# A change to a kernel

A Trainium2 kernel in Tile for eight cores. Each change is traced through the code before it is run; then its result is given, and at the end why.

## The inputs

From the reference program:

~~~python
D_MODEL = 1024
BATCH = 1
SEQ = 1024
DEPTH = 1
MIX_WIDTH = D_MODEL
CONV_WIDTH = MIX_WIDTH // 2
CONV_GROUPS = 8
CONV_K = 3
RET_WIDTH = MIX_WIDTH - CONV_WIDTH
RET_HEADS = 4
RET_HEAD_DIM = RET_WIDTH // RET_HEADS
RET_CHUNK = 128
ROPE_BASE = 10000.0
D_FF = 4 * D_MODEL
NORM_EPS = 1e-6
IN_COLS = 3 * CONV_WIDTH + 4 * RET_WIDTH
kernel_name = "hymba_conv_retention_hybrid"
_drawn_inputs = setup_float32
def setup_float32(seed: int = 0) -> dict:
    key = jax.random.key(0)
    ks = jax.random.split(key, 11)
    f32 = jnp.float32
    x = jax.random.normal(ks[0], (BATCH, SEQ, D_MODEL), f32)
    norm1_g = 1.0 + 0.05 * jax.random.normal(ks[1], (D_MODEL,), f32)
    w_in = jax.random.normal(ks[2], (D_MODEL, IN_COLS), f32) * D_MODEL ** -0.5
    conv_w = jax.random.normal(ks[3], (CONV_K, CONV_WIDTH), f32) * CONV_K ** -0.5
    conv_norm_g = 1.0 + 0.05 * jax.random.normal(ks[4], (CONV_WIDTH,), f32)
    ret_norm_g = 1.0 + 0.05 * jax.random.normal(ks[5], (RET_WIDTH,), f32)
    w_out = jax.random.normal(ks[6], (MIX_WIDTH, D_MODEL), f32) * MIX_WIDTH ** -0.5
    norm2_g = 1.0 + 0.05 * jax.random.normal(ks[7], (D_MODEL,), f32)
    w_up = jax.random.normal(ks[8], (D_MODEL, D_FF), f32) * D_MODEL ** -0.5
    w_down = jax.random.normal(ks[9], (D_FF, D_MODEL), f32) * D_FF ** -0.5
    final_norm_g = 1.0 + 0.05 * jax.random.normal(ks[10], (D_MODEL,), f32)
    return {"x": x, "norm1_g": norm1_g, "w_in": w_in, "conv_w": conv_w,
            "conv_norm_g": conv_norm_g, "ret_norm_g": ret_norm_g, "w_out": w_out,
            "norm2_g": norm2_g, "w_up": w_up, "w_down": w_down,
            "final_norm_g": final_norm_g}
def setup_float32(seed=0):
    import zlib
    import numpy as np
    out = dict(_drawn_inputs(seed))
    spreads = {}
    factors = {'ret_norm_g': 3.195, 'conv_norm_g': 2.812}
    for name, (base, spread) in spreads.items():
        noise = np.random.default_rng([zlib.crc32(name.encode()), seed]).standard_normal(out[name].shape)
        drawn = base * np.exp(spread * noise) if base else spread * noise
        out[name] = __import__('jax').numpy.asarray(drawn.astype(out[name].dtype))
    for name, factor in factors.items():
        out[name] = (out[name] * factor).astype(out[name].dtype)
    return out
def setup_inputs():
    return {k: jnp.asarray(v).astype(jnp.bfloat16) for k, v in setup_float32(0).items()}
~~~

## The kernel

This version passes the check below.

~~~python
import numpy as np
import ml_dtypes
from concourse import mybir, bass
from concourse.libnrt import PhysicalAddress, get_dma_mask_from_physical, logical_to_physical_core_id
from concourse.kernels.custom_comms.operand import DstId, remote_transfer
BF = mybir.dt.bfloat16
F32 = mybir.dt.float32
AF = mybir.ActivationFunctionType
ALU = mybir.AluOpType
ET = mybir.EngineType
EPS = 1e-6
def input_shard_spec():
    return {
        "x": (None, "hbm", None),
        "w_up": (None, "hbm"),
        "w_down": (None, "hbm"),
        "final_norm_g": ("hbm",),
    }
def _tables():
    bf = lambda a: np.ascontiguousarray(a.astype(np.float32)).astype(ml_dtypes.bfloat16)
    ident = np.eye(128)
    swap = np.zeros((128, 128))
    for j in range(128):
        swap[(j + 64) % 128, j] = 1.0
    ones = np.full((128, 128), 1.0 / 128)
    blk = np.kron(np.eye(2), np.full((64, 64), 1.0 / 64))
    cst = bf(np.concatenate([ident, swap, ones, blk], axis=1))
    inv = 1.0 / (10000.0 ** (np.arange(64) / 64.0))
    cs = np.zeros((2, 128, 1024))
    for half in range(2):
        ang = inv[:, None] * (np.arange(512) + 512 * half)[None, :]
        cs[half, :, :512] = np.concatenate([np.cos(ang)] * 2, axis=0)
        cs[half, :, 512:] = np.concatenate([-np.sin(ang), np.sin(ang)], axis=0)
    dec = np.zeros((4, 128, 640))
    zeta = np.zeros((4, 128, 5), np.float32)
    r = np.arange(512)
    for h in range(4):
        lg = np.log(1.0 - 2.0 ** (-5.0 - h))
        f = r[None, :128] - np.arange(128)[:, None]
        dec[h, :, :128] = np.where(f >= 0, np.exp(lg * np.maximum(f, 0)), 0.0) * 128 ** -0.5
        dec[h, :, 128:] = np.exp(lg * (r - 511.0))[None, :]
        zeta[h, :, :4] = (np.exp(lg * (511.0 - r)) * 128 ** -0.5).reshape(4, 128).T
        zeta[h, :, 4] = np.exp(lg * 512.0)
    return cst, bf(cs.reshape(256, 1024)), bf(dec.reshape(512, 640)), zeta.reshape(512, 5)
def _phys(lg, arm):
    return logical_to_physical_core_id(lg, arm.node_id_4, trn_type="TRN2")
def _engines(arm, targets):
    base = arm.logical % 128 - arm.logical % 8
    me = arm.pa.phys
    phs = [_phys(base + t, arm) for t in targets]
    legal = [get_dma_mask_from_physical(me, p) for p in phs]
    per = 16 // len(targets)
    order = sorted(range(len(targets)), key=lambda i: bin(legal[i]).count("1"))
    taken, masks = 0, [0] * len(targets)
    narrow = 0
    for l in legal:
        if bin(l).count("1") < 16:
            narrow |= l
    for i in order:
        free = legal[i] & ~taken
        pick = [e for e in range(16) if free >> e & 1 and not narrow >> e & 1]
        pick += [e for e in range(16) if free >> e & 1 and narrow >> e & 1]
        if bin(legal[i]).count("1") < 16:
            pick = [e for e in range(16) if free >> e & 1]
        pick = pick[:per]
        masks[i] = sum(1 << e for e in pick)
        taken |= masks[i]
    return [(PhysicalAddress.from_phys(p), m) for p, m in zip(phs, masks)]
def _spread_engines(arm):
    me = arm.logical % 8
    base = arm.logical % 128 - me
    phs = [_phys(base + t, arm) for t in range(8)]
    legal = [get_dma_mask_from_physical(arm.pa.phys, p) for p in phs]
    far = 0xffff
    for l in legal:
        far &= l
    split = lambda m: [sum(1 << e for e in es) for es in zip(*[iter([e for e in range(16) if m >> e & 1])] * 2)]
    groups = {True: split(0xffff & ~far), False: split(far)}
    if any(len(g) != 4 for g in groups.values()):
        return _engines(arm, list(range(8)))
    masks = [groups[l == 0xffff][(t ^ me) % 4] for t, l in enumerate(legal)]
    if any(masks[a] & masks[b] for a in range(8) for b in range(a)):
        return _engines(arm, list(range(8)))
    return [(PhysicalAddress.from_phys(p), m) for p, m in zip(phs, masks)]
def _gather_masks(arm):
    base = arm.logical % 128 - arm.logical % 8
    return [get_dma_mask_from_physical(_phys(base + t, arm), _phys(base, arm)) for t in range(8)]
def _xfer(pa, mask, sem, src, dst):
    return remote_transfer(dst_ids=[DstId(rid=pa.rid, pnc=pa.pnc)], dma_engine_mask=mask,
                           remote_sem=sem.sem, src=src, dst=dst)
def kernel(tc, ins, outs):
    nc = tc.nc
    out = outs[0][0]
    x = ins["x"][0]
    cst_np, cs_np, dec_np, zeta_np = _tables()
    cst_d = nc.inline_tensor(cst_np, name="cst_d")
    cs_d = nc.inline_tensor(cs_np, name="cs_d")
    dec_d = nc.inline_tensor(dec_np, name="dec_d")
    zeta_d = nc.inline_tensor(zeta_np, name="zeta_d")
    PE, ACT, DVE, POOL, SP = nc.tensor, nc.scalar, nc.vector, nc.gpsimd, nc.sync
    SYNC = mybir.DependencyInfo(mybir.DependencyClass.Sync, mybir.DependencyReason.DATA)
    with tc.sbuf_pool(name="sb", bufs=1) as sb, tc.psum_pool(name="ps", bufs=8) as ps:
        def bank(name, dt=F32, w=512):
            return ps.tile([128, w], dt, name=name, tag="b")
        flow = []
        def bulk(out_, in_, depth=3, after=()):
            d = SP.dma_start(out=out_, in_=in_)
            if len(flow) >= depth:
                tc.add_manual_dep(d.ins, flow[-depth].ins.name, SYNC, reason="pace")
            for a in after:
                tc.add_manual_dep(d.ins, a.ins.name, SYNC, reason="pace")
            flow.append(d)
            return d
        xq = [sb.tile([128, 2, 1024], BF, name=f"xq{i}", tag="big4", bufs=4) for i in range(2)]
        xt = [xq[t // 2][:, t % 2, :] for t in range(4)]
        cst = sb.tile([128, 512], BF, name="cst")
        g1v = sb.tile([8, 128], BF, name="g1v")
        ACT.dma_start(out=g1v[:], in_=ins["norm1_g"][:].rearrange("(k p) -> k p", p=128))
        for t, q in enumerate((SP, SP, ACT, SP)):
            q.dma_start(out=xt[t], in_=x[128 * t:128 * t + 128, :])
        nc.scalar.preload_act_table_set("natural_log_exp_and_others")
        ident, swap, ones, blk = (cst[:, 128 * i:128 * i + 128] for i in range(4))
        sin = sb.tile([128, 128], BF, name="sin")
        halo = sb.tile([128, 2], BF, name="halo")
        YR = sb.tile([128, 8, 128], BF, name="YR")
        YC = sb.tile([128, 8, 128], BF, name="YC")
        xr = [sb.tile([128, 512], BF, name=f"xr{s}") for s in range(2)]
        u2P = sb.tile([128, 4, 256], BF, name="u2P")
        ss2P = sb.tile([128, 2], F32, name="ss2P")
        hP = [sb.tile([128, 4, 256], BF, name=f"hP{g}") for g in range(4)]
        PIECES = ((0, 0, 512), (1, 0, 256), (1, 256, 128), (1, 384, 128))
        gat = [sb.tile([128, 8, 257], F32, name="gat0"), sb.tile([128, 8, 259], F32, name="gat1")]
        SPAN = ((0, 257), (0, 129), (129, 193), (193, 259))
        SUM = (0, 0, 257, 258)
        warm = sb.tile([128, 512], BF, name="warm")
        DVE.memset(warm[:], 0.0)
        DVE.memset(cst[:, 0:128], 1.0)
        POOL.affine_select(out=cst[:, 0:128], in_=cst[:, 0:128], pattern=[[-1, 128]], compare_op=ALU.is_equal,
                           fill=0.0, base=0, channel_multiplier=1)
        DVE.memset(sin[:], 0.0)
        DVE.memset(halo[:], 0.0)
        eps = sb.tile([128, 1], F32, name="eps")
        DVE.memset(eps[:], EPS)
        pid = SP.partition_id()
        half = SP.snap(pid % 2, min_val=0, max_val=1)
        head = SP.snap(pid // 2, min_val=0, max_val=3)
        hc = SP.snap(head * 128, min_val=0, max_val=384)
        win = ins["w_in"][:].rearrange("(k p) c -> p k c", p=128)
        wz = {}
        wpair = {}
        def load_w(nm, j):
            if nm in "kv":
                wpair["q" if nm == "k" else "g"] = w2 = sb.tile([128, 2, 8, 128], BF, name="wz_" + nm, tag="big4", bufs=4)
                wz[nm] = w2[:, 0]
            elif nm in wpair:
                wz[nm] = wpair[nm][:, 1]
            else:
                wz[nm] = sb.tile([128, 8, 128], BF, name="wz_" + nm)[:]
            bulk(wz[nm], win[:, :, bass.ds(hc + j * 512, 128)], depth=4)
        vec = sb.tile([9, 128], BF, name="vec")
        cs = sb.tile([128, 1024], BF, name="cs")
        dec = sb.tile([128, 640], BF, name="dec")
        zeta = sb.tile([128, 5], F32, name="zeta")
        load_w("k", 4)
        load_w("q", 3)
        load_w("v", 5)
        SP.dma_start(out=cst[:, 128:512], in_=cst_d[:, 128:512])
        bulk(cs[:], cs_d[bass.ds(half * 128, 128), :], depth=4)
        SP.dma_start(out=zeta[:], in_=zeta_d[bass.ds(hc, 128), :])
        load_w("g", 6)
        bulk(dec[:], dec_d[bass.ds(hc, 128), :], depth=4)
        SP.dma_start(out=vec[0:4, :], in_=ins["norm2_g"][:].rearrange("(k p) -> k p", p=128)[bass.ds(half * 4, 4), :])
        SP.dma_start(out=vec[4:7, :], in_=ins["conv_w"][:, bass.ds(hc, 128)])
        SP.dma_start(out=vec[7:8, :], in_=ins["conv_norm_g"][:].rearrange("(a c) -> a c", a=1)[:, bass.ds(hc, 128)])
        SP.dma_start(out=vec[8:9, :], in_=ins["ret_norm_g"][:].rearrange("(a c) -> a c", a=1)[:, bass.ds(hc, 128)])
        load_w("cc", 1)
        load_w("ch", 2)
        load_w("cb", 0)
        wo = sb.tile([128, 8, 512], BF, name="wo")
        wov = ins["w_out"][:].rearrange("(k p) c -> p k c", p=128)
        for kk in (4, 0):
            bulk(wo[:, kk:kk + 4, :], wov[:, kk:kk + 4, bass.ds(half * 512, 512)], depth=2)
        gf = sb.tile([128, 512], BF, name="gf")
        with tc.collective(
            replica_groups=[list(range(8))], sems=15,
            shared_outs=[t[:] for t in (sin, halo, YR, YC, *xr, u2P, ss2P, *hP, *gat)],
        ) as cc:
            s_state, s_halo, s_yr, s_yc, s_x, s_u, s_ss = cc.sems[0:7]
            s_h, s_gat = cc.sems[7:11], cc.sems[11:15]
            def pair_send(src, dst, sem, first_only=False):
                for arm in tc.SwitchCoreId([ET.Pool], n=256):
                    me = arm.logical % 8
                    if first_only and me % 2:
                        cc.wait_inc(sem, 16, acquire=[dst])
                        continue
                    (pa, mask), = _engines(arm, [me ^ 1])
                    cc.remote_dma_fused([_xfer(pa, mask, sem, src, dst)])
                if not first_only:
                    cc.wait_inc(sem, 16, acquire=[dst])
            def spread(src, dst, sem):
                for arm in tc.SwitchCoreId([ET.Pool], n=256):
                    me = arm.logical % 8
                    cc.remote_dma_fused([
                        _xfer(pa, mask, sem, src[:, 128 * (t // 2):128 * (t // 2) + 128], dst[:, me, :])
                        for t, (pa, mask) in enumerate(_spread_engines(arm))])
                cc.wait_inc(sem, 16, acquire=[dst[:]])
            def rms_rstd(dst, ss, n, power=-0.5):
                t = sb.tile(list(ss.shape), F32, name="lnt", tag="lnt", bufs=4)
                ACT.activation(t[:], ss, AF.Ln, bias=eps[:], scale=1.0 / n)
                ACT.activation(dst, t[:], AF.Exp, scale=power)
            xT = sb.tile([128, 8, 512], BF, name="xT", tag="big8", bufs=1)
            ss1 = sb.tile([128, 4], F32, name="ss1")
            rs = sb.tile([128, 4], F32, name="rs")
            def square(t, eng):
                junk = sb.tile([128, 1024], BF, name="junk", tag="t2", bufs=4)
                if eng is ACT:
                    ACT.activation(junk[:], xt[t], AF.Square, accum_out=ss1[:, t:t + 1])
                else:
                    DVE.tensor_tensor_reduce(junk[:], xt[t], xt[t], 1.0, 0.0, ALU.mult, ALU.add, accum_out=ss1[:, t:t + 1])
            def z_rows(z, nm, c0, w):
                for k in range(8):
                    PE.matmul(z, lhsT=wz[nm][:, k, :], rhs=xT[:, k, c0:c0 + w], start=(k == 0), stop=(k == 7))
            def z_tile(nm):
                z = bank("z" + nm)
                z_rows(z[:], nm, 0, 512)
                return z
            def halves(nm, between):
                z = bank("z" + nm)
                z_rows(z[:, 0:256], nm, 0, 256)
                between()
                z_rows(z[:, 256:512], nm, 256, 256)
                return z
            def zcopy(z, nm):
                zb = sb.tile([128, 512], BF, name="zb" + nm, tag="zb", bufs=2)
                ACT.copy(zb[:], z[:])
                return zb
            def swapped(zb, nm):
                sw = bank("sw" + nm)
                PE.matmul(sw[:], lhsT=swap, rhs=zb[:], start=True, stop=True)
                return sw
            def rotate(zb, sw, nm, eng):
                a = sb.tile([128, 512], BF, name="ra" + nm)
                b = sb.tile([128, 512], BF, name="rb" + nm)
                rot = sb.tile([128, 512], BF, name="rr" + nm)
                eng.tensor_tensor(a[:], zb[:], csr[:, 0:512], ALU.mult)
                DVE.tensor_tensor(b[:], sw[:], csr[:, 512:1024], ALU.mult)
                DVE.tensor_tensor(rot[:], a[:], b[:], ALU.add)
                return rot
            def group_sq(src, nm, c0, w):
                sq = sb.tile([128, w], BF, name="sq" + nm, tag="sqg", bufs=3)
                ACT.activation(sq[:], src[:, c0:c0 + w], AF.Square)
                return sq
            def group_rstd(dst, sq, mat, nm, c0, w):
                ms = bank("ms" + nm)
                PE.matmul(ms[:, 0:w], lhsT=mat, rhs=sq[:], start=True, stop=True)
                l = sb.tile([128, w], F32, name="l" + nm, tag="lg", bufs=2)
                ACT.activation(l[:], ms[:, 0:w], AF.Ln, bias=eps[:])
                ACT.activation(dst[:, c0:c0 + w], l[:], AF.Exp, scale=-0.5)
            f32t = lambda nm: sb.tile([128, 512], F32, name=nm, tag="f", bufs=5)
            bft = lambda nm: sb.tile([128, 512], BF, name=nm)
            with tc.manual_schedule(engines={ET.PE, ET.DVE, ET.Activation}):
                wp = bank("wp")
                for i in range(5):
                    PE.matmul(wp[:], lhsT=warm[:, 0:128], rhs=warm[:], start=True, stop=True)
                square(0, ACT)
                for t in range(4):
                    n = 5
                    tp, tq = bank("tp", BF, 1024), bank("tq", BF, 1024)
                    for k in range(8):
                        PE.transpose((tp if k < n else tq)[:, 128 * k:128 * k + 128], xt[t][:, 128 * k:128 * k + 128], ident)
                    if t == 0:
                        gp = bank("gp", BF, 1024)
                        PE.transpose(gp[:, 0:8], g1v[:], cst[0:8, 0:8])
                        g1T = sb.tile([128, 8], F32, name="g1T")
                        DVE.tensor_copy(g1T[:], gp[:, 0:8])
                    tv = tp[:].rearrange("p (k r) -> p k r", k=8)
                    c = slice(128 * t, 128 * t + 128)
                    DVE.tensor_tensor(xT[:, 0:n, c], tv[:, 0:n, :], g1T[:, 0:n].rearrange("p (k a) -> p k a", a=1).broadcast_to([128, n, 128]), ALU.mult)
                    for k in range(n, 8):
                        ACT.activation(xT[:, k, c], tq[:, 128 * k:128 * k + 128], AF.Copy, scale=g1T[:, k:k + 1])
                square(1, ACT)
                square(2, DVE)
                square(3, DVE)
                rms_rstd(rs[:], ss1[:], 1024)
                rh = sb.tile([128, 4], BF, name="rh")
                rl0 = sb.tile([128, 4], BF, name="rl0")
                DVE.tensor_copy(rh[:], rs[:])
                DVE.tensor_tensor(rl0[:], rs[:], rh[:], ALU.subtract)
                zk = halves("k", lambda: None)
                zbk = zcopy(zk, "k")
                rsb = sb.tile([128, 512], F32, name="rsb")
                zq = z_tile("q")
                rbp = bank("rbp")
                for t in range(4):
                    for i, p in enumerate((rh, rl0)):
                        PE.matmul(rbp[:, 128 * t:128 * t + 128], lhsT=p[:, t:t + 1].broadcast_to([128, 128]), rhs=ident, start=(i == 0), stop=(i == 1))
                ACT.copy(rsb[:], rbp[:])
                csr = sb.tile([128, 1024], BF, name="csr", tag="t2", bufs=4)
                DVE.tensor_tensor(csr[:].rearrange("p (j r) -> p j r", j=2), cs[:].rearrange("p (j r) -> p j r", j=2),
                                  rsb[:].rearrange("p (j r) -> p j r", j=1).broadcast_to([128, 2, 512]), ALU.mult)
                zbq = zcopy(zq, "q")
                zv = bank("zv")
                for t in range(4):
                    for k in range(8):
                        PE.matmul(zv[:, 128 * t:128 * t + 128], lhsT=xT[:, k, 128 * t:128 * t + 128], rhs=wz["v"][:, k, :],
                                  start=(k == 0), stop=(k == 7))
                    if t == 1:
                        swk = swapped(zbk, "k")
                kr = rotate(zbk, swk, "k", DVE)
                swq = swapped(zbq, "q")
                qr = rotate(zbq, swq, "q", POOL)
                rsb2 = sb.tile([128, 512], F32, name="rsb2")
                POOL.tensor_tensor(rsb2[:], rsb[:], rsb[:], ALU.mult)
                v = sb.tile([128, 4, 128], BF, name="v")
                for t in range(4):
                    ACT.activation(v[:, t, :], zv[:, 128 * t:128 * t + 128], AF.Copy, scale=rs[:, t:t + 1])
                vps = bank("vps", BF, 1024)
                PE.transpose(vps[:, 0:9], vec[:], cst[0:9, 0:9])
                vt = sb.tile([128, 9], F32, name="vt")
                DVE.tensor_copy(vt[:], vps[:, 0:9])
                taps = sb.tile([128, 3, 128], BF, name="taps")
                for j in range(3):
                    ACT.activation(taps[:, j, :], ident, AF.Copy, scale=vt[:, 4 + j:5 + j])
                kz = sb.tile([128, 4, 128], BF, name="kz")
                def key_rows():
                    kt = bank("kt", BF, 1024)
                    for t in range(4):
                        PE.transpose(kt[:, 128 * t:128 * t + 128], kr[:, 128 * t:128 * t + 128], ident)
                    DVE.tensor_tensor(kz[:], kt[:, 0:512].rearrange("p (t d) -> p t d", t=4),
                                      zeta[:, 0:4].rearrange("p (t a) -> p t a", a=1).broadcast_to([128, 4, 128]), ALU.mult)
                zg = halves("g", key_rows)
                zgs, ga, ge, gl, gd = f32t("zgs"), f32t("ga"), f32t("ge"), f32t("gl"), f32t("gd")
                DVE.tensor_tensor(zgs[:], zg[:], rsb[:], ALU.mult)
                st = bank("st")
                for i in (3, 0, 1, 2):
                    for t in range(i + 1):
                        PE.matmul(st[:, 128 * i:128 * i + 128], lhsT=kz[:, t, :], rhs=v[:, t, :], start=(t == 0), stop=(t == i))
                sout = sb.tile([128, 128], BF, name="sout")
                ACT.activation(sout[:], st[:, 384:512], AF.Copy, scale=zeta[:, 4:5])
                sc_in = sb.tile([128, 3, 128], BF, name="sc_in")
                ACT.copy(sc_in[:].rearrange("p t e -> p (t e)"), st[:, 0:384])
                sc = bank("sc")
                for i in range(4):
                    PE.matmul(sc[:, 128 * i:128 * i + 128], lhsT=kr[:, 128 * i:128 * i + 128], rhs=qr[:, 128 * i:128 * i + 128], start=True, stop=True)
                sm = sb.tile([128, 4, 128], BF, name="sm")
                DVE.tensor_tensor(sm[:], sc[:].rearrange("p (t r) -> p t r", t=4),
                                  dec[:, 0:128].rearrange("p (a r) -> p a r", a=1).broadcast_to([128, 4, 128]), ALU.mult)
                qy = bft("qy")
                POOL.tensor_tensor(qy[:], qr[:], dec[:, 128:640], ALU.mult)
                pair_send(sout[:], sin[:], s_state, first_only=True)
                for arm in tc.SwitchCoreId([ET.Pool], n=256):
                    me = arm.logical % 8
                    targets = [me, me ^ 1]
                    cc.remote_dma_fused([
                        _xfer(pa, mask, s_x, xt[me // 2][:, 512 * (t % 2):512 * (t % 2) + 512], xr[me % 2][:])
                        for t, (pa, mask) in zip(targets, _engines(arm, targets))])
                cc.wait_inc(s_x, 16, acquire=[xr[0][:], xr[1][:]])
                ACT.activation(ga[:], zgs[:], AF.Abs)
                ACT.activation(ge[:], ga[:], AF.Exp, scale=-1.0)
                ACT.activation(gl[:], ge[:], AF.Ln, bias=1.0)
                zcc = z_tile("cc")
                ccb = sb.tile([128, 512], F32, name="ccb")
                DVE.tensor_tensor(ccb[:], zcc[:], rsb2[:], ALU.mult)
                DVE.scalar_tensor_tensor(gd[:], zgs[:], 0.0, gl[:], ALU.min, ALU.subtract)
                o = bank("o")
                PE.matmul(o[:], lhsT=sin[:], rhs=qy[:], start=True, stop=False)
                for i in range(4):
                    c = slice(128 * i, 128 * i + 128)
                    if i:
                        PE.matmul(o[:, c], lhsT=sc_in[:, i - 1, :], rhs=qy[:, c], start=False, stop=False)
                    PE.matmul(o[:, c], lhsT=v[:, i, :], rhs=sm[:, i, :], start=False, stop=(i == 3))
                sqr = group_sq(o, "r", 0, 512)
                gs = bft("gs")
                ACT.activation(gs[:], gd[:], AF.Exp)
                sg = bft("sg")
                rr = bft("rr")
                zch = bank("zch")
                u = sb.tile([128, 512], BF, name="u")
                uh = sb.tile([128, 2], BF, name="uh")
                z_rows(zch[:, 256:512], "ch", 256, 256)
                group_rstd(rr, sqr, ones, "r", 0, 512)
                zch2 = bank("zch2")
                z_rows(zch2[:, 0:256], "ch", 0, 256)
                DVE.tensor_tensor(u[:, 256:512], zch[:, 256:512], ccb[:, 256:512], ALU.mult)
                DVE.tensor_copy(uh[:], u[:, 510:512])
                pair_send(uh[:], halo[:], s_halo, first_only=True)
                DVE.tensor_tensor(sg[:], zgs[:], gs[:], ALU.mult)
                DVE.tensor_tensor(u[:, 0:256], zch2[:, 0:256], ccb[:, 0:256], ALU.mult)
                yr0, yr = bft("yr0"), bft("yr")
                DVE.scalar_tensor_tensor(yr0[:], o[:], vt[:, 8:9], rr[:], ALU.mult, ALU.mult)
                yr_i = DVE.tensor_tensor(yr[:], yr0[:], sg[:], ALU.mult)
                spread(yr, YR, s_yr)
                CB = ((0, 256), (256, 256))
                zcb = [bank(f"zcb{i}") for i in range(2)]
                z_rows(zcb[0][:, 0:128], "cb", 0, 128)
                cv, cvh = bank("cv"), bank("cvh")
                for j in (2, 1, 0):
                    PE.matmul(cv[:, 2:512], lhsT=taps[:, j, :], rhs=u[:, j:j + 510], start=(j == 2), stop=(j == 0))
                PE.matmul(cvh[:, 0:2], lhsT=taps[:, 2, :], rhs=u[:, 0:2], start=True, stop=False)
                PE.matmul(cvh[:, 0:2], lhsT=taps[:, 0, :], rhs=halo[:], start=False, stop=False)
                PE.matmul(cvh[:, 0:1], lhsT=taps[:, 1, :], rhs=halo[:, 1:2], start=False, stop=False)
                PE.matmul(cvh[:, 1:2], lhsT=taps[:, 1, :], rhs=u[:, 0:1], start=False, stop=True)
                cr = sb.tile([128, 512], F32, name="cr")
                DVE.tensor_tensor(cr[:, 2:512], cv[:, 2:512], rsb[:, 2:512], ALU.mult)
                DVE.tensor_tensor(cr[:, 0:2], cvh[:, 0:2], rsb[:, 0:2], ALU.mult)
                z_rows(zcb[0][:, 128:256], "cb", 128, 128)
                z_rows(zcb[1][:, 0:256], "cb", 256, 256)
                po = [bank(f"po{i}") for i in range(4)]
                pc = lambda c: po[c][:, 0:256]
                def residual(c):
                    for q in range(2):
                        PE.matmul(pc(c)[:, 128 * q:128 * q + 128], lhsT=xr[q][:, 128 * c:128 * c + 128], rhs=ident, start=(q == 0), stop=False)
                def out_ret(c):
                    for h in range(4):
                        PE.matmul(pc(c), lhsT=wo[:, 4 + h, 128 * c:128 * c + 128], rhs=YR[:, 2 * h:2 * h + 2, :], start=False, stop=False)
                yc0, rc, yc = bft("yc0"), bft("rc"), bft("yc")
                for i, (c0, w) in enumerate(CB):
                    DVE.tensor_tensor(yc0[:, c0:c0 + w], zcb[i][:, 0:w], cr[:, c0:c0 + w], ALU.mult)
                    sq = sb.tile([128, w], BF, name=f"sqc{i}")
                    DVE.tensor_tensor(sq[:], yc0[:, c0:c0 + w], yc0[:, c0:c0 + w], ALU.mult)
                    group_rstd(rc, sq, blk, f"c{i}", c0, w)
                    if i == 0:
                        for c in range(4):
                            residual(c)
                for c0, w in CB:
                    yc_i = DVE.scalar_tensor_tensor(yc[:, c0:c0 + w], yc0[:, c0:c0 + w], vt[:, 7:8], rc[:, c0:c0 + w], ALU.mult, ALU.mult)
                spread(yc, YC, s_yc)
                for c in range(4):
                    out_ret(c)
                hb = sb.tile([128, 4, 256], BF, name="hb")
                u2 = sb.tile([128, 4, 256], BF, name="u2")
                for c in range(4):
                    for h in range(4):
                        PE.matmul(pc(c), lhsT=wo[:, h, 128 * c:128 * c + 128], rhs=YC[:, 2 * h:2 * h + 2, :], start=False, stop=(h == 3))
                    DVE.tensor_scalar(u2[:, c, :], pc(c), vt[:, c:c + 1], None, ALU.mult)
                    ACT.copy(hb[:, c, :], pc(c))
            wu = [sb.tile([128, 8, 512], BF, name=f"wu{g}", tag="big8" if g == 3 else f"wu{g}", bufs=1) for g in range(4)]
            wuv = ins["w_up"][:].rearrange("(k p) c -> p k c", p=128)
            wdv = ins["w_down"][:].rearrange("(f p) c -> p f c", p=128)
            wd = [sb.tile([128, 4, 512], BF, name=f"wd{i}", tag="big4" if i >= 4 else f"wd{i}", bufs=4 if i >= 4 else 1) for i in range(8)]
            def load_up(g, own, after=()):
                if own:
                    bulk(wu[g][:, 0:4, :], wuv[:, bass.ds(half * 4, 4), 512 * g:512 * g + 512], depth=2, after=after)
                else:
                    bulk(wu[g][:, 4:8, :], wuv[:, bass.ds(4 - half * 4, 4), 512 * g:512 * g + 512], depth=2, after=after)
            def load_down(i, after=()):
                off = half * 16 + 4 * i if i < 4 else 16 - half * 16 + 4 * (i - 4)
                bulk(wd[i][:], wdv[:, bass.ds(off, 4), :], depth=2, after=after)
            load_up(0, True)
            load_up(1, True)
            load_up(0, False, after=(yc_i,))
            load_up(1, False)
            load_up(2, True)
            load_up(2, False)
            load_up(3, True)
            load_up(3, False)
            for i in range(8):
                load_down(i)
            bulk(gf[:], ins["final_norm_g"][:].rearrange("(a c) -> a c", a=1).broadcast_to([128, 512]))
            pair_send(u2[:], u2P[:], s_u)
            hO = [sb.tile([128, 4, 256], BF, name=f"hO{g}", tag="t2", bufs=4) for g in range(4)]
            pu = {}
            def up(b, ks):
                if b not in pu:
                    pu[b] = bank("pu")
                for j in range(2):
                    f = 256 * (b % 2) + 128 * j
                    for k in ks:
                        PE.matmul(pu[b][:, 256 * j:256 * j + 256], lhsT=wu[b // 2][:, k, f:f + 128],
                                  rhs=(u2 if k < 4 else u2P)[:, k % 4, :], start=(k == 0 and j == 0), stop=(k == 7 and j == 1))
            def relu2(b):
                rl = sb.tile([128, 512], BF, name="rl", tag="rl", bufs=3)
                ACT.activation(rl[:], pu[b][:], AF.Relu)
                j = 2 * (b % 2)
                DVE.tensor_tensor(hO[b // 2][:, j:j + 2, :].rearrange("p j r -> p (j r)"), rl[:], rl[:], ALU.mult)
                if b % 2:
                    pair_send(hO[b // 2][:], hP[b // 2][:], s_h[b // 2])
            for b in range(4):
                up(b, range(4))
            hT = bank("hT", BF, 1024)
            for s in range(2):
                for c in range(4):
                    PE.transpose(hT[:, 512 * s + 128 * c:512 * s + 128 * c + 128], hb[:, c, 128 * s:128 * s + 128], ident)
            for b in range(4):
                up(b, range(4, 8))
                relu2(b)
            hres = sb.tile([128, 1024], BF, name="hres")
            DVE.tensor_copy(hres[:], hT[:])
            ss2 = sb.tile([128, 2], F32, name="ss2")
            for s in range(2):
                junk2 = sb.tile([128, 512], BF, name="junk2", tag="junk", bufs=2)
                ACT.activation(junk2[:], hres[:, 512 * s:512 * s + 512], AF.Square, accum_out=ss2[:, s:s + 1])
            pair_send(ss2[:], ss2P[:], s_ss)
            tot2 = sb.tile([128, 2], F32, name="tot2")
            DVE.tensor_tensor(tot2[:], ss2[:], ss2P[:], ALU.add)
            r2 = sb.tile([128, 2], F32, name="r2")
            rms_rstd(r2[:], tot2[:], 1024, power=-1.0)
            for b in range(4, 8):
                up(b, range(8))
                relu2(b)
            fin = [ET.Pool, ET.SP, ET.Activation, ET.DVE]
            def down(i):
                s, c0, w = PIECES[i]
                pd = bank("pd")
                for f in range(8):
                    src = hO[f] if f < 4 else hP[f - 4]
                    for j in range(4):
                        PE.matmul(pd[:, 0:w], lhsT=src[:, j, 128 * s:128 * s + 128], rhs=wd[f][:, j, c0:c0 + w],
                                  start=(f == 0 and j == 0), stop=(f == 7 and j == 3))
                hf = sb.tile([128, w], F32, name=f"hf{i}")
                DVE.scalar_tensor_tensor(hf[:], pd[:, 0:w], r2[:, s:s + 1], hres[:, 512 * s + c0:512 * s + c0 + w], ALU.mult, ALU.add)
                fo = gat[s][:, 0, :]
                a, b = SPAN[i]
                junk3 = sb.tile([128, 512], BF, name="junk3", tag="junk", bufs=2)
                ACT.activation(junk3[:, 0:w], hf[:], AF.Square, accum_out=fo[:, SUM[i]:SUM[i] + 1])
                DVE.tensor_tensor(fo[:, 1 + c0 // 2:1 + (c0 + w) // 2].bitcast(BF), hf[:], gf[:, c0:c0 + w], ALU.mult)
                for arm in tc.SwitchCoreId([ET.Pool], n=256):
                    me = arm.logical % 8
                    masks = _gather_masks(arm)
                    if me == 0:
                        cc.wait_inc(s_gat[i], sum(bin(m).count("1") for m in masks[1:]), acquire=[gat[s][:, 1:8, a:b]])
                        continue
                    pa = PhysicalAddress.from_phys(_phys(arm.logical % 128 - me, arm))
                    cc.remote_dma_fused([_xfer(pa, masks[me], s_gat[i], fo[:, a:b], gat[s][:, me, a:b])])
            def finish(s, ids):
                for arm in tc.SwitchCoreId(fin, n=256):
                    if arm.logical % 8:
                        continue
                    t4 = sb.tile([128, 4], F32, name="t4", tag="t4", bufs=2)
                    by_core = gat[s][:].rearrange("p (r m) a -> p r m a", m=2)
                    DVE.tensor_tensor(t4[:], by_core[:, :, 0, 0], by_core[:, :, 1, 0], ALU.add)
                    if len(ids) > 1:
                        t4b = sb.tile([128, 4], F32, name="t4b")
                        DVE.tensor_reduce(t4b[:], by_core[:, :, :, 257:259], mybir.AxisListType.XY, ALU.add)
                        DVE.tensor_tensor(t4[:], t4[:], t4b[:], ALU.add)
                    r4 = sb.tile([128, 4], F32, name="r4", tag="r4", bufs=2)
                    rms_rstd(r4[:], t4[:], 1024)
                    for p in range(4):
                        ft = sb.tile([128, 2, 512], BF, name="ft", tag="f", bufs=5)
                        for m in ((0, 1), (1, 2)) if p == 0 else ((0, 2),):
                            DVE.tensor_scalar(ft[:, m[0]:m[1], :], gat[s][:, 2 * p + m[0]:2 * p + m[1], 1:257].bitcast(BF),
                                              r4[:, p:p + 1], None, ALU.mult)
                            SP.dma_start(out=out[512 * s + 128 * p:512 * s + 128 * p + 128, 512 * m[0]:512 * m[1]].rearrange("r (m c) -> r m c", c=512),
                                         in_=ft[:, m[0]:m[1], :])
            down(0)
            down(1)
            finish(0, (0,))
            down(2)
            down(3)
            finish(1, (1, 2, 3))
~~~

## The check

Each version is built for the chip and then run in the instruction-level simulator with its race detector on. The run must end, and the outputs must be finite and agree with the reference within bounds. A version can fail by a data race, a semaphore race, a deadlock, NaN or inf, wrong values, a read of memory that it has not written, or a refusal by the build. The simulator fills memory that was never written with NaN and refuses most reads of bytes that still belong to an earlier tile. Tile gives a tile its slot at its first write; tiles of one tag take their slots in the order in which the code first writes them, while other ready work may be reordered; a deadlock over slots is found when the kernel is built.

## Change 1, to the kernel above

~~~diff
--- before.py
+++ after.py
@@ -41,7 +41,8 @@
         dec[h, :, 128:] = np.exp(lg * (r - 511.0))[None, :]
         zeta[h, :, :4] = (np.exp(lg * (511.0 - r)) * 128 ** -0.5).reshape(4, 128).T
         zeta[h, :, 4] = np.exp(lg * 512.0)
-    return cst, bf(cs.reshape(256, 1024)), bf(dec.reshape(512, 640)), zeta.reshape(512, 5)
+    every = np.kron(np.ones((4, 4)), np.eye(32)).astype(np.float32)
+    return cst, bf(cs.reshape(256, 1024)), bf(dec.reshape(512, 640)), zeta.reshape(512, 5), every
 def _phys(lg, arm):
     return logical_to_physical_core_id(lg, arm.node_id_4, trn_type="TRN2")
 def _engines(arm, targets):
@@ -85,6 +86,10 @@
 def _gather_masks(arm):
     base = arm.logical % 128 - arm.logical % 8
     return [get_dma_mask_from_physical(_phys(base + t, arm), _phys(base, arm)) for t in range(8)]
+def _gather_to_blocks(arm):
+    m = _gather_masks(arm)[arm.logical % 8]
+    es = [e for e in range(16) if m >> e & 1]
+    return [sum(1 << e for e in es[q::4]) for q in range(4)]
 def _xfer(pa, mask, sem, src, dst):
     return remote_transfer(dst_ids=[DstId(rid=pa.rid, pnc=pa.pnc)], dma_engine_mask=mask,
                            remote_sem=sem.sem, src=src, dst=dst)
@@ -92,11 +97,12 @@
     nc = tc.nc
     out = outs[0][0]
     x = ins["x"][0]
-    cst_np, cs_np, dec_np, zeta_np = _tables()
+    cst_np, cs_np, dec_np, zeta_np, every_np = _tables()
     cst_d = nc.inline_tensor(cst_np, name="cst_d")
     cs_d = nc.inline_tensor(cs_np, name="cs_d")
     dec_d = nc.inline_tensor(dec_np, name="dec_d")
     zeta_d = nc.inline_tensor(zeta_np, name="zeta_d")
+    every_d = nc.inline_tensor(every_np, name="every_d")
     PE, ACT, DVE, POOL, SP = nc.tensor, nc.scalar, nc.vector, nc.gpsimd, nc.sync
     SYNC = mybir.DependencyInfo(mybir.DependencyClass.Sync, mybir.DependencyReason.DATA)
     with tc.sbuf_pool(name="sb", bufs=1) as sb, tc.psum_pool(name="ps", bufs=8) as ps:
@@ -126,12 +132,10 @@
         YC = sb.tile([128, 8, 128], BF, name="YC")
         xr = [sb.tile([128, 512], BF, name=f"xr{s}") for s in range(2)]
         u2P = sb.tile([128, 4, 256], BF, name="u2P")
-        ss2P = sb.tile([128, 2], F32, name="ss2P")
+        ss2P = sb.tile([128, 5], F32, name="ss2P")
         hP = [sb.tile([128, 4, 256], BF, name=f"hP{g}") for g in range(4)]
-        PIECES = ((0, 0, 512), (1, 0, 256), (1, 256, 128), (1, 384, 128))
-        gat = [sb.tile([128, 8, 257], F32, name="gat0"), sb.tile([128, 8, 259], F32, name="gat1")]
-        SPAN = ((0, 257), (0, 129), (129, 193), (193, 259))
-        SUM = (0, 0, 257, 258)
+        gatA = sb.tile([128, 8, 257], F32, name="gatA")
+        gatB = [sb.tile([128, 8, 65], F32, name=f"gatB{t}") for t in range(4)]
         warm = sb.tile([128, 512], BF, name="warm")
         DVE.memset(warm[:], 0.0)
         DVE.memset(cst[:, 0:128], 1.0)
@@ -181,12 +185,14 @@
         for kk in (4, 0):
             bulk(wo[:, kk:kk + 4, :], wov[:, kk:kk + 4, bass.ds(half * 512, 512)], depth=2)
         gf = sb.tile([128, 512], BF, name="gf")
+        gfq = sb.tile([128, 128], BF, name="gfq")
+        every = sb.tile([128, 128], F32, name="every")
         with tc.collective(
-            replica_groups=[list(range(8))], sems=15,
-            shared_outs=[t[:] for t in (sin, halo, YR, YC, *xr, u2P, ss2P, *hP, *gat)],
+            replica_groups=[list(range(8))], sems=16,
+            shared_outs=[t[:] for t in (sin, halo, YR, YC, *xr, u2P, ss2P, *hP, gatA, *gatB)],
         ) as cc:
             s_state, s_halo, s_yr, s_yc, s_x, s_u, s_ss = cc.sems[0:7]
-            s_h, s_gat = cc.sems[7:11], cc.sems[11:15]
+            s_h, s_gat = cc.sems[7:11], cc.sems[11:16]
             def pair_send(src, dst, sem, first_only=False):
                 for arm in tc.SwitchCoreId([ET.Pool], n=256):
                     me = arm.logical % 8
@@ -457,6 +463,9 @@
             for i in range(8):
                 load_down(i)
             bulk(gf[:], ins["final_norm_g"][:].rearrange("(a c) -> a c", a=1).broadcast_to([128, 512]))
+            for q in range(4):
+                SP.dma_start(out=gfq[32 * q:32 * q + 32, :], in_=ins["final_norm_g"][128 * q:128 * q + 128].rearrange("(a c) -> a c", a=1).broadcast_to([32, 128]))
+            SP.dma_start(out=every[:], in_=every_d[:, :])
             pair_send(u2[:], u2P[:], s_u)
             hO = [sb.tile([128, 4, 256], BF, name=f"hO{g}", tag="t2", bufs=4) for g in range(4)]
             pu = {}
@@ -477,74 +486,106 @@
                     pair_send(hO[b // 2][:], hP[b // 2][:], s_h[b // 2])
             for b in range(4):
                 up(b, range(4))
-            hT = bank("hT", BF, 1024)
-            for s in range(2):
-                for c in range(4):
-                    PE.transpose(hT[:, 512 * s + 128 * c:512 * s + 128 * c + 128], hb[:, c, 128 * s:128 * s + 128], ident)
+            hT, hq = bank("hT", BF, 1024), bank("hq")
+            for c in range(4):
+                PE.transpose(hT[:, 128 * c:128 * c + 128], hb[:, c, 0:128], ident)
+            for t in range(4):
+                for q in range(4):
+                    PE.matmul(hq[32 * q:32 * q + 32, 128 * t:128 * t + 128], lhsT=hb[:, q, 128 + t:256:4], rhs=ident,
+                              start=True, stop=True, tile_position=(0, 32 * q))
             for b in range(4):
                 up(b, range(4, 8))
                 relu2(b)
             hres = sb.tile([128, 1024], BF, name="hres")
-            DVE.tensor_copy(hres[:], hT[:])
-            ss2 = sb.tile([128, 2], F32, name="ss2")
+            DVE.tensor_copy(hres[:, 0:512], hT[:, 0:512])
+            DVE.tensor_copy(hres[:, 512:1024], hq[:])
+            ss2 = sb.tile([128, 5], F32, name="ss2")
             for s in range(2):
                 junk2 = sb.tile([128, 512], BF, name="junk2", tag="junk", bufs=2)
-                ACT.activation(junk2[:], hres[:, 512 * s:512 * s + 512], AF.Square, accum_out=ss2[:, s:s + 1])
+                if s == 0:
+                    ACT.activation(junk2[:], hres[:, 0:512], AF.Square, accum_out=ss2[:, 0:1])
+                for t in range(4 * s):
+                    ACT.activation(junk2[:, 128 * t:128 * t + 128], hres[:, 512 + 128 * t:640 + 128 * t], AF.Square, accum_out=ss2[:, 1 + t:2 + t])
             pair_send(ss2[:], ss2P[:], s_ss)
-            tot2 = sb.tile([128, 2], F32, name="tot2")
+            tot2 = sb.tile([128, 5], F32, name="tot2")
             DVE.tensor_tensor(tot2[:], ss2[:], ss2P[:], ALU.add)
-            r2 = sb.tile([128, 2], F32, name="r2")
-            rms_rstd(r2[:], tot2[:], 1024, power=-1.0)
+            r2 = sb.tile([128, 5], F32, name="r2")
+            rms_rstd(r2[:, 0:1], tot2[:, 0:1], 1024, power=-1.0)
             for b in range(4, 8):
                 up(b, range(8))
                 relu2(b)
             fin = [ET.Pool, ET.SP, ET.Activation, ET.DVE]
-            def down(i):
-                s, c0, w = PIECES[i]
+            hs = [*hO, *hP]
+            def rows(pd, fo, w, r2s, h, g):
+                hf = sb.tile([128, w], F32, name="hf", tag=f"hf{w}", bufs=2)
+                DVE.scalar_tensor_tensor(hf[:], pd, r2s, h, ALU.mult, ALU.add)
+                junk3 = sb.tile([128, 512], BF, name="junk3", tag="junk", bufs=2)
+                ACT.activation(junk3[:, 0:w], hf[:], AF.Square, accum_out=fo[:, 0:1])
+                DVE.tensor_tensor(fo[:, 1:1 + w // 2].bitcast(BF), hf[:], g, ALU.mult)
+            def down_first():
                 pd = bank("pd")
                 for f in range(8):
-                    src = hO[f] if f < 4 else hP[f - 4]
                     for j in range(4):
-                        PE.matmul(pd[:, 0:w], lhsT=src[:, j, 128 * s:128 * s + 128], rhs=wd[f][:, j, c0:c0 + w],
-                                  start=(f == 0 and j == 0), stop=(f == 7 and j == 3))
-                hf = sb.tile([128, w], F32, name=f"hf{i}")
-                DVE.scalar_tensor_tensor(hf[:], pd[:, 0:w], r2[:, s:s + 1], hres[:, 512 * s + c0:512 * s + c0 + w], ALU.mult, ALU.add)
-                fo = gat[s][:, 0, :]
-                a, b = SPAN[i]
-                junk3 = sb.tile([128, 512], BF, name="junk3", tag="junk", bufs=2)
-                ACT.activation(junk3[:, 0:w], hf[:], AF.Square, accum_out=fo[:, SUM[i]:SUM[i] + 1])
-                DVE.tensor_tensor(fo[:, 1 + c0 // 2:1 + (c0 + w) // 2].bitcast(BF), hf[:], gf[:, c0:c0 + w], ALU.mult)
+                        PE.matmul(pd[:], lhsT=hs[f][:, j, 0:128], rhs=wd[f][:, j, :], start=(f == 0 and j == 0), stop=(f == 7 and j == 3))
+                fo = gatA[:, 0, :]
+                rows(pd[:], fo, 512, r2[:, 0:1], hres[:, 0:512], gf[:])
                 for arm in tc.SwitchCoreId([ET.Pool], n=256):
                     me = arm.logical % 8
                     masks = _gather_masks(arm)
                     if me == 0:
-                        cc.wait_inc(s_gat[i], sum(bin(m).count("1") for m in masks[1:]), acquire=[gat[s][:, 1:8, a:b]])
+                        cc.wait_inc(s_gat[4], sum(bin(m).count("1") for m in masks[1:]), acquire=[gatA[:, 1:8, :]])
                         continue
                     pa = PhysicalAddress.from_phys(_phys(arm.logical % 128 - me, arm))
-                    cc.remote_dma_fused([_xfer(pa, masks[me], s_gat[i], fo[:, a:b], gat[s][:, me, a:b])])
-            def finish(s, ids):
+                    cc.remote_dma_fused([_xfer(pa, masks[me], s_gat[4], fo, gatA[:, me, :])])
+            def down(t):
+                pd = bank("pd")
+                for f in range(8):
+                    for j in range(4):
+                        for q in range(4):
+                            PE.matmul(pd[32 * q:32 * q + 32, 0:128], lhsT=hs[f][:, j, 128 + t:256:4], rhs=wd[f][:, j, 128 * q:128 * q + 128],
+                                      start=(f == 0 and j == 0), stop=(f == 7 and j == 3), tile_position=(0, 32 * q))
+                fo = sb.tile([128, 65], F32, name=f"fo{t}")
+                rows(pd[:, 0:128], fo, 128, r2[:, 1 + t:2 + t], hres[:, 512 + 128 * t:640 + 128 * t], gfq[:])
+                for arm in tc.SwitchCoreId([ET.Pool], n=256):
+                    me = arm.logical % 8
+                    pa = PhysicalAddress.from_phys(_phys(arm.logical % 128 - me, arm))
+                    part = slice(32 * (me // 2), 32 * (me // 2) + 32)
+                    cc.remote_dma_fused([
+                        _xfer(pa, m, s_gat[t], fo[32 * q:32 * q + 32, :], gatB[t][part, 4 * (me % 2) + q, :])
+                        for q, m in enumerate(_gather_to_blocks(arm))])
+                    if me == 0:
+                        cc.wait_inc(s_gat[t], sum(bin(m).count("1") for m in _gather_masks(arm)), acquire=[gatB[t][:]])
+            def finish_first():
                 for arm in tc.SwitchCoreId(fin, n=256):
                     if arm.logical % 8:
                         continue
-                    t4 = sb.tile([128, 4], F32, name="t4", tag="t4", bufs=2)
-                    by_core = gat[s][:].rearrange("p (r m) a -> p r m a", m=2)
+                    t4 = sb.tile([128, 4], F32, name="t4")
+                    by_core = gatA[:].rearrange("p (r m) a -> p r m a", m=2)
                     DVE.tensor_tensor(t4[:], by_core[:, :, 0, 0], by_core[:, :, 1, 0], ALU.add)
-                    if len(ids) > 1:
-                        t4b = sb.tile([128, 4], F32, name="t4b")
-                        DVE.tensor_reduce(t4b[:], by_core[:, :, :, 257:259], mybir.AxisListType.XY, ALU.add)
-                        DVE.tensor_tensor(t4[:], t4[:], t4b[:], ALU.add)
-                    r4 = sb.tile([128, 4], F32, name="r4", tag="r4", bufs=2)
+                    r4 = sb.tile([128, 4], F32, name="r4")
                     rms_rstd(r4[:], t4[:], 1024)
                     for p in range(4):
                         ft = sb.tile([128, 2, 512], BF, name="ft", tag="f", bufs=5)
-                        for m in ((0, 1), (1, 2)) if p == 0 else ((0, 2),):
-                            DVE.tensor_scalar(ft[:, m[0]:m[1], :], gat[s][:, 2 * p + m[0]:2 * p + m[1], 1:257].bitcast(BF),
-                                              r4[:, p:p + 1], None, ALU.mult)
-                            SP.dma_start(out=out[512 * s + 128 * p:512 * s + 128 * p + 128, 512 * m[0]:512 * m[1]].rearrange("r (m c) -> r m c", c=512),
-                                         in_=ft[:, m[0]:m[1], :])
+                        DVE.tensor_scalar(ft[:], gatA[:, 2 * p:2 * p + 2, 1:257].bitcast(BF), r4[:, p:p + 1], None, ALU.mult)
+                        SP.dma_start(out=out[128 * p:128 * p + 128, :].rearrange("r (m c) -> r m c", c=512), in_=ft[:])
+            def finish(t):
+                for arm in tc.SwitchCoreId(fin, n=256):
+                    if arm.logical % 8:
+                        continue
+                    t1 = sb.tile([128, 1], F32, name=f"t1_{t}")
+                    DVE.tensor_reduce(t1[:], gatB[t][:, :, 0], mybir.AxisListType.X, ALU.add)
+                    r1 = sb.tile([128, 1], F32, name=f"r1_{t}")
+                    rms_rstd(r1[:], t1[:], 1024)
+                    ft = sb.tile([128, 8, 128], BF, name="ft", tag="f", bufs=5)
+                    DVE.tensor_scalar(ft[:], gatB[t][:, :, 1:65].bitcast(BF), r1[:], None, ALU.mult)
+                    SP.dma_start(out=out[512 + t:1024:4, :], in_=ft[:].rearrange("p s c -> p (s c)"))
+            tm = bank("tm")
+            PE.matmul(tm[:, 0:4], lhsT=every[:], rhs=tot2[:, 1:5], start=True, stop=True)
+            rms_rstd(r2[:, 1:5], tm[:, 0:4], 1024, power=-1.0)
+            down_first()
             down(0)
-            down(1)
-            finish(0, (0,))
-            down(2)
-            down(3)
-            finish(1, (1, 2, 3))
+            finish_first()
+            for t in range(1, 4):
+                down(t)
+                finish(t - 1)
+            finish(3)
~~~

### Trace

1. Hunks, in order.
 - `_tables` returns a fifth array, `every = kron(ones(4,4), eye(32))`, fp32 [128,128].
 - `_gather_to_blocks` deals a core's gather mask into four parts.
 - `every_d` is a new inline tensor.
 - `ss2P` grows to 5 columns. `gat` becomes `gatA` [128,8,257] and four `gatB` [128,8,65].
 - `gfq` and `every` are new SBUF tiles; sems go 15 to 16, with `s_gat` of five.
 - Five SP loads fill `gfq` and `every`.
 - The residual of rows 128..255 goes to a new bank `hq` by column-tiled matmuls; `ss2`, `tot2`, `r2` have 5 columns.
 - `down` and `finish` are rewritten; `rows` is new; `tm` is a new bank; `lnt`, `f`, `junk`, `hf512`, `hf128` tags are used.

2. `every` and the masks. `every[32a+i, 32b+j]` is 1 where i = j. With 8 engines, `es[q::4]` gives 2 per part; with 16, 4 per part. The parts are disjoint and their popcounts add to the mask's popcount.

3. Load sources. `final_norm_g` is read by the old line as one 512-long row, so `[128*q:128*q+128]` ends at 512 for q=3. The four loads fill partitions 0..31, 32..63, 64..95, 96..127 of `gfq`; all are written before `rows` reads `gfq[:]`. `every` is fp32 on both sides, so SP does no cast.

4. Residual slices. `hb[:, q, 128 + t:256:4]` has 32 columns: t=0 runs 128..252, t=1 129..253, t=3 131..255. Against `ident` the output at partition 32q+i, column 128t+c is local row 128+t+4i, column 128q+c. Over t and q all 128 partitions and 512 fp32 columns (2048 bytes, one bank) are written before `DVE.tensor_copy(hres[:, 512:1024], hq[:])`. `hT` is read only at 0:512, which its four transposes write.

5. Does each `start=True` in `hq` spoil an earlier t? The Trainium skill's PSUM page says that the first flag clears bits, not data, over the bank and the quadrants written. Each group here is one matmul, so nothing later accumulates and the old columns stay.

6. Four open groups in `pd`. At f=0, j=0 the starts go to partitions 0, 32, 64, 96 in turn, then the next trips accumulate. A middle trip, f=3, j=2, adds to bits set in its own quadrant; the last is f=7, j=3. Would q=1's start clear q=0's bits? The same page makes the zero region quadrant-wise and calls groups in different quadrants independent. The output start matches `tile_position=(0, 32 * q)`, and all share row tile 0, so the collision between different row tiles does not arise.

7. Arithmetic of `down`. `hs=[*hO,*hP]` keeps the old pairing with `wd[f]`. `pd[32q+i, c]` is row 128+t+4i, column 128q+c. `hres[:, 512+128t:...]` has that same layout, and `gfq` holds gains 128q+c on that quadrant. The operands agree.

8. Second-norm sums. For s=0 the loop `range(4 * s)` is empty and column 0 is made; for s=1, t=0..3 makes columns 1..4. Every column of `ss2` is written before `pair_send`. The exchange adds the partner's 512 columns. `tm[m,n]` sums `tot2[p,1+n]` over p with the same i, hence all four quadrants, and repeats it to every quadrant. Both matmul operands are fp32, and ScalarE may read `tm` in PSUM. `r2[:,0:1]` and `r2[:,1:5]` together fill `r2`.

9. PSUM slots. After the mixer's `po` banks drain into `u2` and `hb`, live tiles are four `pu`, `hT`, `hq`: six of eight. `hq` needs `hb`, already copied out of `po`, so no wait runs backwards. `pu[0..3]` are freed by `relu2`, `hT`/`hq` by the `hres` copies; `tm` and the `pd` banks follow, each drained by an operation that waits for no later bank.

10. The packets. `fo{t}` has 65 words: word 0 is the sum, words 1..64 hold 128 bf16; both are written. Source `fo[32q:32q+32,:]` and destination `gatB[t][part, 4*(me%2)+q, :]` are both [32,65]. For me=0 the slots are 0..3 at partitions 0..31; me=3 gives 4..7 at 32..63; me=7 gives 4..7 at 96..127. The eight cores cover 4 partition blocks times 8 slots exactly, without overlap.

11. Semaphores. For `gatB` core 0 also sends to itself, as `spread` does when t equals me, and its wait sums all eight masks. For `gatA` core 0 writes slot 0 locally and waits on `masks[1:]`. Each of the five semaphores serves one gather, so no other increments can meet the wait. Core 0 issues its own sends before it waits, and the others wait on nothing from core 0 here: no cycle.

12. Is `gatB` read before arrival? `finish(t)` reads it only on core 0, and `acquire=[gatB[t][:]]` covers the whole tile after the full count. No local write touches it.

13. `finish(t)`. `gatB[t][:, :, 0]` reduces eight 128-column sums to [128,1], making 1024 columns. `[:, :, 1:65].bitcast(BF)` is [128,8,128], matching `ft`. Partition 32r+i goes to DRAM row 512+t+4(32r+i) = 512+128r+t+4i, the row that pair r computed. Slots 4m+q give column 512m+128q. `out[512 + t:1024:4, :]` has 128 rows for each t, and the four sets are disjoint.

14. Tags. `lnt` now has eight uses over four buffers, yet each is consumed by its own Exp directly after Ln. `ft` is 2048 bytes under `f`, still eight uses after the gate tiles. `hf128` rotates over two slots, its readers being ScalarE and VectorE, neither awaiting a later `hf`.

15. Space. Gathers go from 16512 to 16544 bytes; `gfq`, `every`, the `fo` tiles and `hf` add roughly 3 KiB. The printed tiles total about 197 KB against about 213 KB usable, so there is room.

16. Weighing. The riskiest new access is the interleaved accumulation of four quadrants in `pd`; the quadrant-wise zero region with `tile_position=(0, 32 * q)` closes it. The scatter into `gatB` is closed by the full-mask wait. What remains is whether the builder accepts 32-partition remote transfers and column tiles of 32; the printed lines give no reason for refusal. The forecast is a pass.

Verdict before the run: it passes the check (chance of passing: 80 in 100).

### Result

The version passed the check.

## Why change 1 passed

A near version read memory that it had not written, or went out of bounds:

~~~text
concourse.bass_interp.WorkerFailure: Worker process crashed during simulation: 1 (exit code 1)
Worker 1 raised ValueError: ft_5399: access pattern [[32768, 4], [1, 32768]] at element offset 0, with 2-byte elements, spans bytes [0, 65536) of each partition, counted from the tensor's first byte there, but the tensor's bytes there are [0, 2048). On trn2 a run past the end does not wrap into the next partition: it lands on whatever is allocated after the tensor in the same one. Keep the access inside the tensor, or allocate one tensor that covers the whole range
~~~

From that version to this one:

~~~diff
--- before.py
+++ after.py
@@ -492,5 +492,5 @@
             for t in range(4):
                 for q in range(4):
-                    PE.matmul(hq[32 * q:32 * q + 32, 128 * t:128 * t + 128], lhsT=hb[:, q, 128 + 32 * t:160 + 32 * t], rhs=ident,
+                    PE.matmul(hq[32 * q:32 * q + 32, 128 * t:128 * t + 128], lhsT=hb[:, q, 128 + t:256:4], rhs=ident,
                               start=True, stop=True, tile_position=(0, 32 * q))
             for b in range(4):
@@ -543,5 +543,5 @@
                     for j in range(4):
                         for q in range(4):
-                            PE.matmul(pd[32 * q:32 * q + 32, 0:128], lhsT=hs[f][:, j, 128 + 32 * t:160 + 32 * t], rhs=wd[f][:, j, 128 * q:128 * q + 128],
+                            PE.matmul(pd[32 * q:32 * q + 32, 0:128], lhsT=hs[f][:, j, 128 + t:256:4], rhs=wd[f][:, j, 128 * q:128 * q + 128],
                                       start=(f == 0 and j == 0), stop=(f == 7 and j == 3), tile_position=(0, 32 * q))
                 fo = sb.tile([128, 65], F32, name=f"fo{t}")
@@ -579,6 +579,5 @@
                     ft = sb.tile([128, 8, 128], BF, name="ft", tag="f", bufs=5)
                     DVE.tensor_scalar(ft[:], gatB[t][:, :, 1:65].bitcast(BF), r1[:], None, ALU.mult)
-                    SP.dma_start(out=out[512:1024, :].rearrange("(p t i) c -> t p i c", p=4, t=4)[t],
-                                 in_=ft[:].rearrange("(p i) s c -> p i (s c)", p=4))
+                    SP.dma_start(out=out[512 + t:1024:4, :], in_=ft[:].rearrange("p s c -> p (s c)"))
             tm = bank("tm")
             PE.matmul(tm[:, 0:4], lhsT=every[:], rhs=tot2[:, 1:5], start=True, stop=True)
~~~

The delicate place is the store in `finish`, where 128 SBUF partitions must reach output rows that are not consecutive. The Trainium skill's DMA page gives the deciding rule: an SBUF-side access takes its partition from dim 0 alone, and later steps run inside that partition.

The near version kept blocks of 32 rows per `t`, so partition 32p+i belonged to row 512+128p+32t+i. No single row step covers that, and `ft` was split as `"(p i) s c -> p i (s c)"`, leaving `i` to step partitions in a later dim. The message shows the result: `[[32768, 4], [1, 32768]]`. The step 32768 is 32 partitions of 1024 elements, and `i` has merged with the columns into a run of 65536 bytes in a tensor with 2048 per partition.

This version uses `hb[:, q, 128 + t:256:4]` and `hs[f][:, j, 128 + t:256:4]`. Partition 32r+i now holds row 512+t+4(32r+i), one step of 4 over all 128 partitions. The irregularity moves to the DRAM side, `out[512 + t:1024:4, :]`, and `ft[:].rearrange("p s c -> p (s c)")` merges only free dims: 128 partitions of 1024 elements, exactly 2048 bytes. The chip was not run.

The trace in hindsight. The forecast was right. Step 13 decided it: it derived row 512+t+4(32r+i) and the column 512m+128q, which is why one stepped slice serves all 128 partitions. It did not test the SBUF side of that store against the dim 0 rule, and step 16 put the greatest risk in `pd` instead. The pass settles step 16's doubt: the build took the 32-partition transfers and the column tiles. Step 2's engine counts rested on mask functions whose bodies are not printed.

To carry over. When a change stores an SBUF tile to scattered output rows, check that the tile's partitions stay whole in dim 0 and that any row blocking is expressed on the DRAM side; if no single row step fits, look at how the rows were dealt to partitions.
